# A change to a kernel

A Trainium2 kernel in Tile for eight cores. Each change is traced through the code before it is run; then its result is given, and at the end why.

## The inputs

From the reference program:

~~~python
D_MODEL = 1024
BATCH = 1
SEQ = 512
DEPTH = 2
CTX_LEN = 256
GRID_W = 64
HEAD_DIM = 64
ROPE_THETA = 10000.0
NORM_EPS = 1e-6
MOD_CHUNKS = 6
GLA_HEADS = 4
GLA_DK = 32
GLA_DV = 64
GLA_GATE_RANK = 16
GLA_GATE_TAU = 16.0
GLA_CHUNK = 64
GLA_WIDTH = GLA_HEADS * GLA_DV
SWA_Q_HEADS = 6
SWA_KV_HEADS = 2
SWA_WINDOW = 128
SWA_BLOCK = 128
SWA_WIDTH = SWA_Q_HEADS * HEAD_DIM
GQA_Q_HEADS = 6
GQA_KV_HEADS = 2
GQA_BLOCK = 128
GQA_WIDTH = GQA_Q_HEADS * HEAD_DIM
MIX_WIDTH = GLA_WIDTH + SWA_WIDTH + GQA_WIDTH
IN_SIZES = (
    GLA_HEADS * GLA_DK,
    GLA_HEADS * GLA_DK,
    GLA_WIDTH,
    GLA_WIDTH,
    2 * GLA_GATE_RANK,
    SWA_WIDTH,
    SWA_KV_HEADS * HEAD_DIM,
    SWA_KV_HEADS * HEAD_DIM,
    GQA_WIDTH,
    GQA_KV_HEADS * HEAD_DIM,
    GQA_KV_HEADS * HEAD_DIM,
)
IN_TOTAL = sum(IN_SIZES)
FFN_DIM = 2816
FFN_CONV = 3
kernel_name = "hybrid_gla_swa_gqa_prefix_dit"
_drawn_inputs = setup_float32
def setup_float32(seed: int = 0) -> dict:
    key = jax.random.key(0)
    ks = jax.random.split(key, 24)
    f32 = jnp.float32
    D, L, F = D_MODEL, DEPTH, FFN_DIM
    def nrm(k, shape, scale):
        return jax.random.normal(k, shape, f32) * scale
    return {
        'x': nrm(ks[0], (BATCH, SEQ, D), 1.0),
        'c': nrm(ks[1], (BATCH, D), 1.0),
        'ctx': nrm(ks[2], (BATCH, CTX_LEN, D), 1.0),
        'c_ctx': nrm(ks[3], (D,), 1.0),
        'w_mod': nrm(ks[4], (L, D, MOD_CHUNKS * D), 0.5 * D ** -0.5),
        'b_mod': nrm(ks[5], (L, MOD_CHUNKS * D), 0.01),
        'attn_pre_norm': 1.0 + nrm(ks[6], (L, D), 0.05),
        'attn_post_norm': 1.0 + nrm(ks[7], (L, D), 0.05),
        'ffn_pre_norm': 1.0 + nrm(ks[8], (L, D), 0.05),
        'ffn_post_norm': 1.0 + nrm(ks[9], (L, D), 0.05),
        'w_in': nrm(ks[10], (L, D, IN_TOTAL), D ** -0.5),
        'gla_w_gate': nrm(ks[11], (L, 2, GLA_GATE_RANK, GLA_HEADS * GLA_DK), GLA_GATE_RANK ** -0.5),
        'gla_b_gate': nrm(ks[12], (L, 2, GLA_HEADS * GLA_DK), 0.1),
        'gla_out_norm': 1.0 + nrm(ks[13], (L, GLA_DV), 0.05),
        'swa_sink': nrm(ks[14], (L, SWA_Q_HEADS), 0.5),
        'gqa_q_norm': 1.0 + nrm(ks[15], (L, HEAD_DIM), 0.05),
        'gqa_k_norm': 1.0 + nrm(ks[16], (L, HEAD_DIM), 0.05),
        'w_out': nrm(ks[17], (L, MIX_WIDTH, D), MIX_WIDTH ** -0.5),
        'ffn_w_up': nrm(ks[18], (L, D, 2 * F), D ** -0.5),
        'ffn_conv_w': nrm(ks[19], (L, FFN_CONV, 2 * F), FFN_CONV ** -0.5),
        'ffn_conv_b': nrm(ks[20], (L, 2 * F), 0.01),
        'ffn_w_down': nrm(ks[21], (L, F, D), F ** -0.5),
    }
def setup_float32(seed=0):
    import zlib
    import numpy as np
    out = dict(_drawn_inputs(seed))
    spreads = {}
    factors = {'ffn_post_norm': 2.726,
     'gla_b_gate': 3.56,
     'gla_out_norm': 3.241,
     'swa_sink': 8.0,
     'gqa_q_norm': 8.0,
     'gqa_k_norm': 8.0,
     'ffn_conv_b': 8.0}
    for name, (base, spread) in spreads.items():
        noise = np.random.default_rng([zlib.crc32(name.encode()), seed]).standard_normal(out[name].shape)
        drawn = base * np.exp(spread * noise) if base else spread * noise
        out[name] = jnp.asarray(drawn.astype(out[name].dtype))
    for name, factor in factors.items():
        out[name] = (out[name] * factor).astype(out[name].dtype)
    return out
def setup_inputs():
    return {k: jnp.asarray(v).astype(jnp.bfloat16) for k, v in setup_float32(0).items()}
~~~

## The kernel

This version passes the check below. Parts that the changes do not touch are left out, as marked.

~~~python
import ml_dtypes
import numpy as np
import concourse.bass as bass
from concourse import mybir
BF = mybir.dt.bfloat16
F32 = mybir.dt.float32
ACT = mybir.ActivationFunctionType
ALU = mybir.AluOpType
AXX = mybir.AxisListType.X
CORES = ("core_a", "core_b", "hbm")
GROUP = [list(range(8))]
EPS = 1e-6
# ... lines 13 to 22 left out
def _tables():
    bf = ml_dtypes.bfloat16
    inv = 10000.0 ** (-np.arange(16, dtype=np.float64) / 16)
    rope = np.zeros((8, 96, 2, 64), np.float32)
    rope[:, :, 0, :] = 1.0
    for r in range(8):
        col = np.arange(64)
        ar = np.full((64, 1), float(r)) * inv[None]
        ac = col[:, None] * inv[None]
# ... lines 32 to 47 left out
    mk = np.zeros((96, 2, 96), np.float32)
    s, t = pos[:, None], pos[None, :]
    for d in range(2):
        inc = same & ((s <= t) if d == 0 else (s >= t))
        mid = blk * 32 + (15 if d == 0 else 16)
# ... lines 53 to 58 left out
    cpk = np.zeros((8, 128, 512 + 390 + 192 + 192), np.float32)
    cpk[:, :, 0:512] = mask
    cpk[:, 0:96, 512:902] = tri.reshape(96, 390)
    cpk[:, 0:96, 902:1094] = lk.reshape(96, 192)
    cpk[:, 0:96, 1094:1286] = mk.reshape(96, 192)
    return dict(
        rope=rope.reshape(8, 96, 128),
        cpk=cpk.astype(bf),
        ident=np.eye(128, dtype=np.float32).astype(bf),
    )
def kernel(tc, ins, outs):
    nc = tc.nc
    E = mybir.EngineType
    with (
# ... lines 73 to 85 stand in the diff
        self.cc = self.cm.__enter__()
        self.outs = outs
        self.i = 0
    def send(self, src, pat, kind="repeat"):
        d, sem = self.outs[self.i], self.cc.sems[self.i]
        n = self.cc.remote_dma_broadcast_einops(d, src, remote_sem=sem, **{kind: pat})
        self.cc.wait_inc(sem, n, acquire=[d])
# ... lines 93 to 114 stand in the diff
        return wk.tile(shape, dt, name="f15", tag="f15", bufs=3)
# ... lines 116 to 122 stand in the diff
        SP.dma_start(out=wmod[:, 0, 1024 * c:1024 * c + 1024], in_=ins["w_mod"][0, :, 1024 * c:1024 * c + 1024])
    xb = wk.tile([96, 1024], BF, name="xb", tag="xn", bufs=2)
    S.dma_start(out=xb[0:64, :], in_=ins["x"][0])
    S.dma_start(out=xb[64:96, :], in_=ins["ctx"][0])
    ident = cst.tile([128, 128], BF, name="ident")
    SP.dma_start(out=ident[:], in_=nc.inline_tensor(tb["ident"], name="ident_t")[:, :])
    rows = cst.tile([128, 128], BF, name="rows")
# ... lines 130 to 177 stand in the diff
    qDbd = cst.tile([128, 2, 4, 96], BF, name="qDbd")
# ... lines 179 to 184 stand in the diff
    S.activation(cf[:, 2:4], cf[:, 0:2], ACT.Exp, scale=-1.0)
    S.activation(cf[:, 4:6], cf[:, 2:4], ACT.Ln, bias=1.0)
    V.scalar_tensor_tensor(out=cf[:, 0:2], in0=c_sb[:], scalar=0.0, in1=cf[:, 4:6], op0=ALU.min, op1=ALU.subtract)
    S.activation(cf[:, 6:8], cf[:, 0:2], ACT.Exp)
    V.tensor_tensor(out=sc[:], in0=cf[:, 6:8], in1=c_sb[:], op=ALU.mult)
    def mod_cols(groups, dst):
        pt = one()
        n = 0
        for l, c in groups:
            for k in range(8):
                T.matmul(pt[:, 2 * n:2 * n + 2], lhsT=wmod[:, l, c * 1024 + k * 128:c * 1024 + k * 128 + 128], rhs=sc[:], start=True, stop=True)
                n += 1
# ... lines 197 to 202 stand in the diff
    V.tensor_copy(rT[:], rp[:, 0:128])
    def mod_finish(l, red, which, out):
        c0 = 48 * l + 24 * which
        for j in range(2):
            b = rT[:, c0 + 8 * j:c0 + 8 * j + 8].unsqueeze(2).to_broadcast([128, 8, 2])
# ... lines 208 to 220 stand in the diff
        for n in range(2):
            junk = wk.tile([96, 512], BF, name="junk", tag="junk")
            S.activation(junk[0:nt], x[0:nt, 512 * n:512 * n + 512], ACT.Square, accum_out=ss[0:nt, n:n + 1])
            if n == 0:
                V.tensor_scalar(ss[0:nt, 2:3], ss[0:nt, 0:1], 1.0 / 1024, EPS, op0=ALU.mult, op1=ALU.add)
        rs = wk.tile([96, 1], F32, name="rs", tag="rs", bufs=2)
        S.activation(rs[0:nt], ss[0:nt, 1:2], ACT.Ln, scale=1.0 / 1024, bias=ss[0:nt, 2:3])
        S.activation(rs[0:nt], rs[0:nt], ACT.Exp, scale=-0.5)
        return rs
    def norm_T(nm, nt):
        rs = norm_stat(nm, nt)
# ... lines 232 to 247 stand in the diff
    sb_ = one()
    skv = smr[:, 384:396].rearrange("o (l h q) -> o l h q", l=2, h=2)
    for h in range(2):
# ... lines 251 to 255 left out
    sinks = cst.tile([128, 8], F32, name="sinks")
    V.tensor_copy(sinks[:, 0:7], sb_[:, 0:7])
    V.tensor_copy(sinks[0:64, 7:8], sb_[0:64, 7:8])
    gon = cst.tile([96, 2, 64], BF, name="gon")
    V.tensor_copy(gon[:].rearrange("p l d -> p (l d)"), bc[0:96, 256:384])
    kc = cst.tile([96, 3, 64], F32, name="kc")
    ks = cst.tile([96, 3, 2, 64], F32, name="ks")
    qc = cst.tile([96, 2, 64], F32, name="qc")
    qs = cst.tile([96, 2, 64], F32, name="qs")
    lr = lambda ap: ap.unsqueeze(1).to_broadcast([96, 2, 64])
    V.tensor_copy(kc[:, 0], rope[:, 0])
    V.tensor_tensor(out=kc[:, 1:3], in0=lr(rope[:, 0]), in1=bc[0:96, 128:256].rearrange("p (l d) -> p l d", l=2), op=ALU.mult)
    V.tensor_tensor(out=qc[:], in0=lr(rope[:, 0]), in1=bc[0:96, 0:128].rearrange("p (l d) -> p l d", l=2), op=ALU.mult)
    V.tensor_copy(ks[:, 0], lr(rope[:, 1]))
    for b in range(2):
        sn = rope[:, 1].rearrange("p (a b c) -> p a b c", a=2, b=2)[:, :, b]
        for l in range(2):
            wkn = bc[0:96, 128 + 64 * l:192 + 64 * l].rearrange("p (a b c) -> p a b c", a=2, b=2)[:, :, 1 - b]
            wqn = bc[0:96, 64 * l:64 + 64 * l].rearrange("p (a b c) -> p a b c", a=2, b=2)[:, :, 1 - b]
            for h in range(2):
# ... lines 276 to 284 stand in the diff
        cwv = ins["ffn_conv_w"][:, :, :].rearrange("l t (a n) -> (l t a) n", a=2)
        cbv = ins["ffn_conv_b"][:, :].rearrange("l (a n) -> (l a) n", a=2)
        P.memset(rows2[:], 0.0)
        SP.dma_start(out=rows2[0:16, :], in_=ins["attn_post_norm"].rearrange("l (r q) -> (l r) q", q=128))
        SP.dma_start(out=rows2[16:32, :], in_=ins["ffn_post_norm"].rearrange("l (r q) -> (l r) q", q=128))
        for f in range(3):
            m = 128 if f < 2 else 96
            SP.dma_start(out=rows2[32 + 16 * f:44 + 16 * f, 0:m], in_=cwv[:, bass.ds(pid * 352 + 128 * f, m)])
            SP.dma_start(out=rows2[44 + 16 * f:48 + 16 * f, 0:m], in_=cbv[:, bass.ds(pid * 352 + 128 * f, m)])
    def cwc(l, f, part, tap):
        return 32 + 16 * f + (12 + l * 2 + part if tap == 3 else l * 6 + tap * 2 + part)
# ... lines 296 to 304 left out
        SP.dma_start(out=W["out"][:, 0:2, :], in_=ins["w_out"][l, 0:256, :].rearrange("(k p) n -> p k n", p=128))
# ... lines 306 to 313 left out
    def load_wdn(l, fs, gate=None):
# ... lines 315 to 324 left out
    def gate_matrix(l, j, red):
        c0 = 48 * l + 16 + 24 * j
        gs = wk.tile([128, 8, 2], F32, name="gs", tag="gs", bufs=2)
        gb = wk.tile([128, 8, 2], BF, name="gb", tag="gb", bufs=2)
        V.tensor_tensor(out=gs[:], in0=red, in1=rT[:, c0:c0 + 8].unsqueeze(2).to_broadcast([128, 8, 2]), op=ALU.add)
        V.tensor_tensor(out=gb[:], in0=gs[:], in1=cw[:, 16 * j + 8 * l:16 * j + 8 * l + 8].unsqueeze(2).to_broadcast([128, 8, 2]), op=ALU.mult)
        nt = 96 if l == 0 else 64
        pt = big()
        for k in range(8):
            T.matmul(pt[0:64, 128 * k:128 * k + 128], lhsT=gb[:, k, 0:1].to_broadcast([128, 64]), rhs=ident[:], start=True, stop=True)
            if l == 0:
                T.matmul(pt[64:96, 128 * k:128 * k + 128], lhsT=gb[:, k, 1:2].to_broadcast([128, 32]), rhs=ident[:], start=True, stop=True, tile_position=(0, 64))
        S.copy(GM[l][0:nt, j], pt[0:nt, :])
    def post(l, j, po, nt, dst=None):
        ss = wk.tile([96, 3], F32, name="ss", tag="ss", bufs=2)
        ts = []
        for n in range(2):
            sl = slice(512 * n, 512 * n + 512)
# ... lines 343 to 352 left out
        for n in range(2):
            sl = slice(512 * n, 512 * n + 512)
            o = x[0:nt, sl] if dst is None else dst[n]
            V.scalar_tensor_tensor(out=o, in0=ts[n][0:nt], scalar=rs[0:nt], in1=x[0:nt, sl], op0=ALU.mult, op1=ALU.add)
    def rstd_of(out, ss, scale, n):
        S.activation(out, ss, ACT.Ln, scale=scale, bias=eps[0:n])
        S.activation(out, out, ACT.Exp, scale=-0.5)
    mp1 = cst.tile([128, 96], F32, name="mp1")
    for l in range(2):
        L0 = l == 0
        nt = 96 if L0 else 64
        nb = 3 if L0 else 2
        w = W["in"]
        hT = wk.tile([128, 8, 96], BF, name="hT", tag="hT", bufs=2)
        ptv = ptv0 if L0 else norm_T("a", 96)
        ktl = wk.tile([128, 2, 8, 64], BF, name="ktl", tag="ktl")
# ... lines 369 to 375 stand in the diff
        def projT(out, cols):
            for k in range(8):
                T.matmul(out, lhsT=w[:, k, cols[0]:cols[1]], rhs=hT[:, k, :], start=k == 0, stop=k == 7)
        kv = big()
        for k in range(8):
            T.matmul(kv[0:96, 0:256], lhsT=hT[:, k, :], rhs=w[:, k, 1184:1440], start=k == 0, stop=k == 7)
            T.matmul(kv[0:96, 512:768], lhsT=hT[:, k, :], rhs=w[:, k, 1824:2080], start=k == 0, stop=k == 7)
        kvv = kv[0:96, :].rearrange("p (g c) -> p g c", g=2)
        sq = f15([96, 128])
        S.activation(sq[:], kvv[:, 1, 0:128], ACT.Square)
        v_sb = wk.tile([96, 2, 128], BF, name="v_sb", tag="v_sb")
        S.copy(v_sb[:], kvv[:, :, 128:256])
        coll.send(v_sb[:].rearrange("p g c -> p (g c)"), "R p f -> S R p f")
        rk = wk.tile([96, 2], F32, name="rk", tag="rk")
        V.tensor_reduce(out=rk[:], in_=sq[:].rearrange("p (h d) -> p h d", h=2), axis=AXX, op=ALU.add)
# ... lines 391 to 395 left out
        V.tensor_tensor(out=t1[:], in0=kvv[:, :, 0:128].rearrange("p g (h d) -> p g h d", h=2), in1=kcv, op=ALU.mult)
# ... lines 397 to 403 left out
        V.tensor_tensor(out=k_bf[:, 0], in0=t1[:, 0], in1=t2[:, 0], op=ALU.add)
        V.tensor_tensor(out=t1[:, 1], in0=t1[:, 1], in1=t2[:, 1], op=ALU.add)
        V.tensor_tensor(out=k_bf[:, 1], in0=t1[:, 1], in1=rk[:].unsqueeze(2).to_broadcast([96, 2, 64]), op=ALU.mult)
        def k_out():
            pk = oneb()
            pkv = pk[:, 0:192].rearrange("p (g t) -> p g t", g=2)
            for g in range(2):
                T.transpose(pkv[:, g], k_bf[:, g].rearrange("p h d -> p (h d)"), ident[0:96, 0:96])
            kT = wk.tile([128, 2, 96], BF, name="kT", tag="kT")
# ... lines 413 to 420 stand in the diff
        kvg = one()
# ... lines 422 to 429 stand in the diff
        S.activation(ga[:], ga[:], ACT.Ln, bias=1.0)
        la = wk.tile([96, 256], BF, name="la", tag="la")
# ... lines 432 to 439 stand in the diff
        khe = f15([96, 2, 128])
        S.activation(khe[:].rearrange("p a n -> p (a n)"), kh[0:96, 0:256], ACT.Exp)
        khat = wk.tile([96, 2, 128], BF, name="khat", tag="khat")
        V.tensor_tensor(out=khat[:], in0=khe[:], in1=kvg[0:96, 0:128].unsqueeze(1).to_broadcast([96, 2, 128]), op=ALU.mult)
        bT = one()
# ... lines 445 to 449 left out
        clip = f15([128, 2, 96])
        V.tensor_scalar(clip[:], bTv[:, :, 0:96], 40.0, -40.0, op0=ALU.min, op1=ALU.max)
        gst = wk.tile([128, 8, 2, 2, 65], F32, name="gst", tag="hl")
        coll = Coll(tc, [gst[:].rearrange("p r a b n -> p r (a b n)")])
# ... lines 454 to 465 left out
        V.tensor_tensor(out=gpk[:, :, 0, 64], in0=eI[:, :, 96], in1=eI[:, :, 97], op=ALU.mult)
        V.tensor_copy(gpk[:, :, 1, 64], eI[:, :, 98])
        for d in range(2):
            f, s = (0, 1) if d == 0 else (1, 0)
# ... lines 470 to 489 stand in the diff
                    out=u2[:].rearrange("p h (a b c) -> p h a b c", a=2, b=2)[:, :, :, b],
                    in0=qp.rearrange("p (h a b c) -> p h a b c", h=6, a=2, b=2)[:, :, :, 1 - b],
                    in1=st.rearrange("p (a b c) -> p a b c", a=2, b=2)[:, :, b].unsqueeze(1).to_broadcast([96, 6, 2, 16]),
                    op=ALU.mult)
            ov = q_bf[:, g].rearrange("p q h d -> p h q d")
# ... lines 495 to 509 stand in the diff
            for h in range(2):
                r = slice(64 * h, 64 * h + 64)
                S.copy(qbd_l[r, g, :, h], pqv[r, :, 0:64])
                if L0:
                    S.copy(qbd_c[r, g, :, h], pqv[r, :, 64:96])
        vl = wk.tile([128, 4, 256], BF, name="vl", tag="vl")
        vc = wk.tile([128, 2, 256], BF, name="vc", tag="vc")
        for a in range(2):
            SP.dma_start(out=vl[64 * a:64 * a + 64], in_=vg[:, 0:64, :].rearrange("(b a) p f -> a p b f", a=2)[a])
        for a in range(4):
            SP.dma_start(out=vc[32 * a:32 * a + 32], in_=vg[:, 64:96, :].rearrange("(b a) p f -> a p b f", a=4)[a])
        if L0:
            load_rows2()
            load_wmod(0, 2, 6)
            load_wmod(1, 0, 6)
        load_wout(l)
        qk = wk.tile([128, 2, 96], F32, name="qk", tag="qk")
        S.activation(qk[:, 0], pqk[:, 0:96], ACT.Copy, scale=32.0 ** -0.5)
# ... lines 528 to 531 left out
        S.activation(eDn[:], clip[:], ACT.Exp, scale=-1.0)
        for h in range(4):
            r = slice(32 * h, 32 * h + 32)
            P.tensor_tensor(out=qDbd[r, :, h, :], in0=eD[r], in1=qk[r, 0].unsqueeze(1).to_broadcast([32, 2, 96]), op=ALU.mult)
        kD = wk.tile([128, 2, 96], BF, name="kD", tag="kD")
        P.tensor_tensor(out=kD[:], in0=eDn[:], in1=qk[:, 1].unsqueeze(1).to_broadcast([128, 2, 96]), op=ALU.mult)
        qI = wk.tile([128, 2, 96], BF, name="qI", tag="qI")
        P.tensor_tensor(out=qI[:], in0=eI[:, :, 0:96], in1=qk[:, 0].unsqueeze(1).to_broadcast([128, 2, 96]), op=ALU.mult)
# ... lines 540 to 542 left out
        def pass1(g):
            negm = wk.tile([128, 5], F32, name="negm", tag="negm", bufs=2)
            st_[g, "negm"] = negm
            if L0:
                s2 = one()
                qc_ = qbd_c[:, g].rearrange("p q h t -> p (q h t)")
                T.matmul(s2[:, 0:256], lhsT=qc_[:, 0:128], rhs=kcs[g], start=True, stop=True)
                T.matmul(s2[0:64, 256:512], lhsT=qc_[:, 128:192], rhs=kcs[g], start=True, stop=True)
            for p in range(3):
                s1 = big()
                lh = qbd_l[:, g, p].rearrange("p h t -> p (h t)")
                T.matmul(s1[:, 512:768], lhsT=lh, rhs=kcs[g], start=True, stop=True)
                T.matmul(s1[:, 0:512], lhsT=lh, rhs=kls[g], start=True, stop=g == 1)
                if g == 0:
                    T.matmul(s1[:, 0:512], lhsT=ident[:], rhs=mask, start=False, stop=True)
                V.tensor_reduce(out=negm[:, p:p + 1], in_=s1[:, 0:768], axis=AXX, op=ALU.max, negate=True)
            if L0:
                V.tensor_reduce(out=negm[:, 3:4], in_=s2[:, 0:256], axis=AXX, op=ALU.max, negate=True)
                V.tensor_reduce(out=negm[0:64, 4:5], in_=s2[0:64, 256:512], axis=AXX, op=ALU.max, negate=True)
        def mid(g):
# ... lines 563 to 593 left out
        def pass2(g):
            PT = wk.tile([128, 6, 3, 2, 64], BF, name="PT", tag="PT", bufs=2)
            st_[g, "PT"] = PT
            dg = st_[g, "dg"]
            for tp in range(3):
                s3 = big()
                for i in range(2):
                    t = 2 * tp + i
                    kk = kls[g][:, 128 * t:128 * t + 128] if t < 4 else kcs[g][:, 128 * (t - 4):128 * (t - 4) + 128]
                    o = s3[:, 512 * i:512 * i + 384]
                    T.matmul(o, lhsT=kk, rhs=qbd_l[:, g].rearrange("p q h t -> p (q h t)"), start=True, stop=False)
                    if g == 0 and t < 4:
                        T.matmul(o, lhsT=mask[:, 128 * t:128 * t + 128], rhs=ident3[:].rearrange("p q t -> p (q t)"), start=False, stop=False)
                    T.matmul(o, lhsT=ones[:], rhs=dg[:].rearrange("p q t -> p (q t)"), start=False, stop=True)
                S.activation(PT[:, 2 * tp:2 * tp + 2].rearrange("p i q h t -> p i (q h t)"), s3[:].rearrange("p (i n) -> p i n", i=2)[:, :, 0:384], ACT.Exp, scale=0.125)
            if L0:
                dgc = st_[g, "dgc"]
                qc_ = qbd_c[:, g].rearrange("p q h t -> p (q h t)")
                PTc = wk.tile([128, 2, 3, 2, 32], BF, name="PTc", tag="PTc", bufs=2)
                st_[g, "PTc"] = PTc
                s4 = one()
                for i in range(2):
                    o = s4[:, 192 * i:192 * i + 192]
                    T.matmul(o, lhsT=kcs[g][:, 128 * i:128 * i + 128], rhs=qc_, start=True, stop=False)
                    T.matmul(o[:, 0:128], lhsT=ones[:], rhs=dgc[:, 0:128], start=False, stop=False)
                    T.matmul(o[:, 128:192], lhsT=ones[0:64, :], rhs=dgc[0:64, 128:192], start=False, stop=True)
                S.activation(PTc[:].rearrange("p i q h t -> p (i q h t)"), s4[:, 0:384], ACT.Exp, scale=0.125)
        mixT = wk.tile([128, 8, 96], BF, name="mixT", tag="mixT")
        def av(g):
# ... lines 623 to 640 left out
            for h in range(2):
                r = slice(64 * h, 64 * h + 64)
# ... lines 643 to 645 left out
                if L0:
                    for t in range(2):
                        T.matmul(po[r, 192:288], lhsT=vc[:, t, 128 * g + 64 * h:128 * g + 64 * h + 64], rhs=PTc[:, t, :, h, :], start=t == 0, stop=t == 1)
            nn = 288 if L0 else 192
            rc = wk.tile([128, 288], F32, name="rc", tag="rc", bufs=2)
            S.activation(rc[:, 0:nn], pd[:, 0:nn], ACT.Ln)
            S.activation(rc[:, 0:nn], rc[:, 0:nn], ACT.Exp, scale=-1.0)
# ... lines 653 to 668 stand in the diff
        S.activation(ra[:], ra[:], ACT.Ln, bias=1.0)
        rwt = wk.tile([96, 256], F32, name="rwt", tag="rwt")
        V.scalar_tensor_tensor(out=ra[:], in0=rr_[0:96, 0:256], scalar=0.0, in1=ra[:], op0=ALU.min, op1=ALU.subtract)
# ... lines 672 to 677 stand in the diff
        V.memset(CT[:, 1, 7], 0.0)
        for i in range(8):
            j = 7 - i
            dst = CT[:, 0, i + 1] if i < 7 else LT[:, 0, 0]
            V.scalar_tensor_tensor(out=dst, in0=CT[:, 0, i], scalar=gst[:, i, 0, 1, 64:65], in1=gst[:, i, 0, 1, 0:64], op0=ALU.mult, op1=ALU.add)
            dst = CT[:, 1, j - 1] if j > 0 else LT[:, 1, 7]
            V.scalar_tensor_tensor(out=dst, in0=CT[:, 1, j], scalar=gst[:, j, 1, 1, 64:65], in1=gst[:, j, 1, 1, 0:64], op0=ALU.mult, op1=ALU.add)
        for i in range(7):
            j = 7 - i
            V.scalar_tensor_tensor(out=LT[:, 0, i + 1], in0=LT[:, 0, i], scalar=gst[:, i, 0, 0, 64:65], in1=gst[:, i, 0, 0, 0:64], op0=ALU.mult, op1=ALU.add)
            V.scalar_tensor_tensor(out=LT[:, 1, j - 1], in0=LT[:, 1, j], scalar=gst[:, j, 1, 0, 64:65], in1=gst[:, j, 1, 0, 0:64], op0=ALU.mult, op1=ALU.add)
        En = wk.tile([128, 2, 3, 64], F32, name="En", tag="En")
        for d in range(2):
            f, s = (0, 1) if d == 0 else (1, 0)
            V.tensor_copy(En[:, d, f].unsqueeze(1), LT[:, d, bass.ds(pid, 1), :])
# ... lines 693 to 711 stand in the diff
                T.matmul(og[32 * b:32 * b + 32, 0:256], lhsT=qI[:, d, 32 * b:32 * b + 32], rhs=Sbd[:, d, b], start=d == 0, stop=False, skip_group_check=True)
        for d in range(2):
            for h in range(4):
                T.matmul(og[0:nt, 64 * h:64 * h + 64], lhsT=attm[:, d, h, 0:nt], rhs=vg_bf[:, 64 * h:64 * h + 64], start=False, stop=d == 1, skip_group_check=True)
        osq = f15([96, 256])
        S.activation(osq[0:nt], og[0:nt, 0:256], ACT.Square)
        ro = wk.tile([96, 4], F32, name="ro", tag="ro")
        V.tensor_reduce(out=ro[0:nt], in_=osq[0:nt].rearrange("p (h d) -> p h d", h=4), axis=AXX, op=ALU.add)
        rstd_of(ro[0:nt], ro[0:nt], 1.0 / 64, nt)
        oy = f15([96, 4, 64])
# ... lines 722 to 744 stand in the diff
        if L0:
# ... lines 746 to 759 stand in the diff
        S.preload_act_table(ACT.Silu)
        if L0:
            mod_cols([(1, c) for c in (0, 1, 3, 4, 2, 5)], mp1[:])
            gate_matrix(0, 1, mr1[:, 48:64].rearrange("p (k s) -> p k s", k=8))
            mg2 = f3([128, 8, 96])
            coll = Coll(tc, [mg2[:]])
            coll.send(mp1[:], "R p f -> S p R f")
        N = 769 if L0 else 512
        act = wk.tile([128, 3, 8, 96], BF, name="act", tag="PT", bufs=2)
        ad = wk.tile([128, 3, 8, 96], BF, name="ad", tag="PT", bufs=2)
        ms = (128, 128, 96)
        coll = Coll(tc, [ad[0:ms[f], f, :, 0:nt] for f in range(3)])
# ... lines 772 to 802 stand in the diff
        def down(f, r, n):
            m = ms[f]
            return T.matmul(pf[0:nt, 512 * n:512 * n + 512], lhsT=ad[0:m, f, r, 0:nt], rhs=W["dn"][0:m, f, r, 512 * n:512 * n + 512], start=f == 0 and r == 0, stop=f == 2 and r == 7)
        if L0:
            mr2 = cst.tile([128, 96], F32, name="mr2")
            V.tensor_reduce(out=mr2[:], in_=mg2[:].rearrange("p r f -> p f r"), axis=AXX, op=ALU.add)
            mod_finish(1, mr2[:, 0:32].rearrange("p (a k s) -> p a k s", a=2, k=8), 0, AB[1][0])
            mod_finish(1, mr2[:, 32:64].rearrange("p (a k s) -> p a k s", a=2, k=8), 1, AB[1][1])
            gate_matrix(1, 0, mr2[:, 64:80].rearrange("p (k s) -> p k s", k=8))
# ... lines 812 to 817 left out
        for n in range(2):
            for r in range(8):
                mm = down(2, r, n)
# ... lines 821 to 827 left out
    coll = Coll(tc, [xg[:, 0], xg[:, 1]])
# ... lines 829 to 832 left out
        SP.dma_start(out=outs[0][0].rearrange("(r p) f -> p r f", r=8)[:, :, 512 * n:512 * n + 512], in_=xg[:, n])
~~~

## The check

Each version is built for the chip and then run in the instruction-level simulator with its race detector on. The run must end, and the outputs must be finite and agree with the reference within bounds. A version can fail by a data race, a semaphore race, a deadlock, NaN or inf, wrong values, a read of memory that it has not written, or a refusal by the build. The simulator fills memory that was never written with NaN and refuses most reads of bytes that still belong to an earlier tile. Tile gives a tile its slot at its first write; tiles of one tag take their slots in the order in which the code first writes them, while other ready work may be reordered; a deadlock over slots is found when the kernel is built. The race detector takes semaphore waits and drains, with what follows from them, as order. Queue order serves between TensorE's matmuls and transposes, except in the row-tile case below; on another engine it does not order a compute instruction's write after an earlier compute instruction's read, whatever the distance. It also counts as data races, when nothing orders them, two engines on one PSUM bank and 32-partition quadrant, reads included; two matmuls from different row tiles of one tiling mode into one bank and quadrant; and two Pool instructions in which different Q7 cores both read or both write the same 16 partitions, the cores being counted from each operand's start partition. A wait on an engine's compute instruction covers its earlier compute instructions. Most reads of SBUF or PSUM bytes last written under another tensor's name are refused, padding included.

## Change 1, to the kernel above

~~~diff
--- before.py
+++ after.py
@@ -73,13 +73,12 @@
         tc.sbuf_pool(name="cst", bufs=1) as cst,
         tc.sbuf_pool(name="wts", bufs=1) as wts,
         tc.sbuf_pool(name="wk", bufs=1) as wk,
-        tc.psum_pool(name="ps2", bufs=2) as ps2,
-        tc.psum_pool(name="ps1", bufs=4) as ps1,
+        tc.psum_pool(name="ps", bufs=1) as ps,
         nc.allow_low_precision(reason="bf16 operands, fp32 accumulation"),
     ):
         pid = nc.partition_id()
         with tc.manual_schedule(engines={E.PE, E.Activation, E.DVE, E.Pool, E.SP}):
-            _body(tc, nc, pid, ins, outs, cst, wts, wk, ps2, ps1)
+            _body(tc, nc, pid, ins, outs, cst, wts, wk, ps)
 class Coll:
     def __init__(self, tc, outs):
         self.cm = tc.collective(replica_groups=GROUP, shared_outs=outs, sems=len(outs))
@@ -93,22 +92,29 @@
         self.i += 1
         if self.i == len(self.outs):
             self.cm.__exit__(None, None, None)
-def _body(tc, nc, pid, ins, outs, cst, wts, wk, ps2, ps1):
+def _body(tc, nc, pid, ins, outs, cst, wts, wk, ps):
     V, S, P, T = nc.vector, nc.scalar, nc.gpsimd, nc.tensor
     SP = nc.sync
     tb = _tables()
     def big():
-        return ps2.tile([128, 1024], F32, name="big", tag="big")
+        return ps.tile([128, 1024], F32, name="big", tag="big", bufs=2, offset=0)
     def one():
-        return ps1.tile([128, 512], F32, name="one", tag="one")
+        return ps.tile([128, 512], F32, name="one", tag="one", bufs=4, offset=8192)
     def oneb():
-        return ps1.tile([128, 1024], BF, name="oneb", tag="one")
+        return ps.tile([128, 1024], BF, name="oneb", tag="one", bufs=4, offset=8192)
+    def bigx():
+        return ps.tile([128, 1024], F32, name="bigx", tag="bigx", bufs=2, offset=8192)
     def after(dma, on):
         tc.add_manual_dep(
             dma.ins, on.ins.name,
             mybir.DependencyInfo(mybir.DependencyClass.Sync, mybir.DependencyReason.DATA),
             reason="pace the load",
         )
+    mark = cst.tile([1, 64], F32, name="mark")
+    marks = [0]
+    def marker():
+        marks[0] += 1
+        return P.memset(mark[:, marks[0]:marks[0] + 1], 0.0)
     def f3(shape, dt=F32):
         return wk.tile(shape, dt, name="f3", tag="f3", bufs=3)
     def f15(shape, dt=F32):
@@ -116,7 +122,7 @@
     S.preload_act_table_set(NLE)
     c_sb = cst.tile([128, 2], BF, name="c_sb")
     SP.dma_start(out=c_sb[:, 0:1], in_=ins["c"][0, :].rearrange("(p o) -> p o", o=1))
-    S.dma_start(out=c_sb[:, 1:2], in_=ins["c_ctx"][:].rearrange("(p o) -> p o", o=1))
+    SP.dma_start(out=c_sb[:, 1:2], in_=ins["c_ctx"][:].rearrange("(p o) -> p o", o=1))
     wd_all = wts.tile([128, 24 * 1024], BF, name="wmod", tag="wd")
     wmod = wd_all[:, 0:12288].rearrange("p (l n) -> p l n", l=2)
     for c in range(2):
@@ -130,48 +136,41 @@
     SP.dma_start(out=rows[0:96, :], in_=ins["b_mod"].rearrange("l (r q) -> (l r) q", q=128))
     SP.dma_start(out=rows[96:112, :], in_=ins["attn_pre_norm"].rearrange("l (r q) -> (l r) q", q=128))
     SP.dma_start(out=rows[112:128, :], in_=ins["ffn_pre_norm"].rearrange("l (r q) -> (l r) q", q=128))
+    smr = cst.tile([1, 396], BF, name="smr")
+    SP.dma_start(out=smr[:, 0:128], in_=ins["gqa_q_norm"].rearrange("(o l) d -> o (l d)", o=1))
+    SP.dma_start(out=smr[:, 128:256], in_=ins["gqa_k_norm"].rearrange("(o l) d -> o (l d)", o=1))
+    SP.dma_start(out=smr[:, 256:384], in_=ins["gla_out_norm"].rearrange("(o l) d -> o (l d)", o=1))
+    SP.dma_start(out=smr[:, 384:396], in_=ins["swa_sink"].rearrange("(o l) d -> o (l d)", o=1))
     W = {}
     def load_win(l, pieces, gate=None):
         if pieces[0] == 0:
             W["in"] = wts.tile([128, 8, 2080], BF, name="w_in", tag="w_in")
-        parts = [(1184, 1440), (1824, 2080), (128, 464), (464, 800), (800, 1184), (1440, 1824), (0, 128)]
+        parts = [(1184, 1440), (1824, 2080), (128, 464), (464, 800), (1440, 1824), (800, 1184), (0, 128)]
         src = ins["w_in"][l].rearrange("(k p) n -> p k n", p=128)
         for i in pieces:
             a, b = parts[i]
             d = SP.dma_start(out=W["in"][:, :, a:b], in_=src[:, :, a:b])
             if gate is not None:
                 after(d, gate)
-    load_win(0, [0, 1])
     rope = cst.tile([96, 2, 64], F32, name="rope")
-    S.dma_start(out=rope[:].rearrange("p a d -> p (a d)"), in_=nc.inline_tensor(tb["rope"], name="rope_t")[bass.ds(pid, 1), :, :].rearrange("o p f -> (o p) f"))
+    SP.dma_start(out=rope[:].rearrange("p a d -> p (a d)"), in_=nc.inline_tensor(tb["rope"], name="rope_t")[bass.ds(pid, 1), :, :].rearrange("o p f -> (o p) f"))
     cpk = cst.tile([128, 1286], BF, name="cpk")
-    S.dma_start(out=cpk[:], in_=nc.inline_tensor(tb["cpk"], name="cpk_t")[bass.ds(pid, 1), :, :].rearrange("o p f -> (o p) f"))
+    SP.dma_start(out=cpk[:], in_=nc.inline_tensor(tb["cpk"], name="cpk_t")[bass.ds(pid, 1), :, :].rearrange("o p f -> (o p) f"))
     mask = cpk[:, 0:512]
     tri = cpk[0:96, 512:902].rearrange("p (a n) -> p a n", a=2)
     lk = cpk[0:96, 902:1094].rearrange("p (a n) -> p a n", a=2)
     mk = cpk[0:96, 1094:1286].rearrange("p (a n) -> p a n", a=2)
-    smr = cst.tile([1, 396], BF, name="smr")
-    S.dma_start(out=smr[:, 0:128], in_=ins["gqa_q_norm"].rearrange("(o l) d -> o (l d)", o=1))
-    S.dma_start(out=smr[:, 128:256], in_=ins["gqa_k_norm"].rearrange("(o l) d -> o (l d)", o=1))
-    S.dma_start(out=smr[:, 256:384], in_=ins["gla_out_norm"].rearrange("(o l) d -> o (l d)", o=1))
-    S.dma_start(out=smr[:, 384:396], in_=ins["swa_sink"].rearrange("(o l) d -> o (l d)", o=1))
+    load_win(0, [0])
     wg = []
     for l in range(2):
         t = cst.tile([33, 256], BF, name=f"wg{l}")
         V.memset(t[:], 0.0)
         wg.append(t)
-    for l in range(2):
-        for dd in range(2):
-            SP.dma_start(out=wg[l][16 * dd:16 * dd + 16, 128 * dd:128 * dd + 128], in_=ins["gla_w_gate"][l, dd])
-        SP.dma_start(out=wg[l][32:33, :], in_=ins["gla_b_gate"][l:l + 1].rearrange("o a n -> o (a n)"))
     eps = cst.tile([128, 1], F32, name="eps")
     V.memset(eps[:], EPS)
     ones = cst.tile([128, 128], BF, name="ones")
     V.memset(ones[:], 1.0)
     x = cst.tile([96, 1024], F32, name="x")
-    mp0 = cst.tile([128, 32], F32, name="mp0")
-    mg0 = cst.tile([128, 8, 32], F32, name="mg0")
-    coll = Coll(tc, [mg0[:]])
     qbd_l = cst.tile([128, 2, 3, 2, 64], BF, name="qbd_l")
     qbd_c = cst.tile([128, 2, 3, 2, 32], BF, name="qbd_c")
     zT = cst.tile([33, 96], BF, name="zT")
@@ -179,6 +178,14 @@
     Sbd = cst.tile([128, 2, 3, 256], BF, name="Sbd")
     ident3 = cst.tile([128, 3, 128], BF, name="ident3")
     GM = [cst.tile([96, 2, 1024], BF, name=f"GM{l}") for l in range(2)]
+    P.memset(qbd_l[:], 0.0)
+    P.memset(qbd_c[:], 0.0)
+    V.memset(zT[32:33, :], 1.0)
+    P.memset(qDbd[:], 0.0)
+    P.memset(Sbd[:], 0.0)
+    mp0 = cst.tile([128, 32], F32, name="mp0")
+    mg0 = cst.tile([128, 8, 32], F32, name="mg0")
+    coll = Coll(tc, [mg0[:]])
     sc = cst.tile([128, 2], BF, name="sc")
     cf = cst.tile([128, 8], F32, name="cf")
     S.activation(cf[:, 0:2], c_sb[:], ACT.Abs)
@@ -197,6 +204,8 @@
         S.copy(dst, pt[:, 0:2 * n])
     mod_cols([(0, 0), (0, 1)], mp0[:])
     coll.send(mp0[:], "R p f -> S p R f")
+    mk0 = marker()
+    V.tensor_copy(x[:], xb[:])
     rT = cst.tile([128, 128], F32, name="rT")
     rp = oneb()
     T.transpose(rp[:, 0:128], rows[:], ident[:])
@@ -208,13 +217,12 @@
             V.tensor_tensor(out=out[:, 1 - j], in0=red[:, j], in1=b, op=ALU.add)
         wv = rT[:, 96 + 16 * which + 8 * l:104 + 16 * which + 8 * l].unsqueeze(2).to_broadcast([128, 8, 2])
         V.scalar_tensor_tensor(out=out[:, 0], in0=out[:, 0], scalar=1.0, in1=wv, op0=ALU.add, op1=ALU.mult)
+    load_win(0, [1, 2, 3, 4, 5, 6], gate=mk0)
+    for l in range(2):
+        for dd in range(2):
+            SP.dma_start(out=wg[l][16 * dd:16 * dd + 16, 128 * dd:128 * dd + 128], in_=ins["gla_w_gate"][l, dd])
+        SP.dma_start(out=wg[l][32:33, :], in_=ins["gla_b_gate"][l:l + 1].rearrange("o a n -> o (a n)"))
     AB = [[cst.tile([128, 2, 8, 2], F32, name=f"AB{l}{w}") for w in range(2)] for l in range(2)]
-    V.tensor_copy(x[:], xb[:])
-    V.memset(qbd_l[:], 0.0)
-    V.memset(qbd_c[:], 0.0)
-    V.memset(zT[32:33, :], 1.0)
-    P.memset(qDbd[:], 0.0)
-    P.memset(Sbd[:], 0.0)
     V.tensor_copy(ident3[:], ident[:].unsqueeze(1).to_broadcast([128, 3, 128]))
     def norm_stat(nm, nt):
         ss = wk.tile([96, 3], F32, name="ss", tag="ss", bufs=2)
@@ -232,16 +240,23 @@
         xn = wk.tile([96, 1024], BF, name="xn", tag="xn", bufs=2)
         V.tensor_scalar(xn[0:nt, 0:640], x[0:nt, 0:640], rs[0:nt], None, op0=ALU.mult)
         S.activation(xn[0:nt, 640:1024], x[0:nt, 640:1024], ACT.Copy, scale=rs[0:nt])
-        pt = oneb()
-        ptv = pt[:, 0:768].rearrange("p (k t) -> p k t", k=8)
-        for k in range(8):
-            T.transpose(ptv[:, k, 0:nt], xn[0:nt, 128 * k:128 * k + 128], ident[0:nt, 0:nt])
-        return ptv
-    def modulate(ptv, ab, hT, ctx, ks):
-        for k in ks:
-            V.tensor_scalar(hT[:, k, 0:64], ptv[:, k, 0:64], ab[:, 0, k, 0:1], ab[:, 1, k, 0:1], op0=ALU.mult, op1=ALU.add)
+        pts = []
+        for a, b in ((0, 5), (5, 8)):
+            pt = oneb()
+            ptv = pt[:, 0:96 * (b - a)].rearrange("p (k t) -> p k t", k=b - a)
+            for k in range(a, b):
+                T.transpose(ptv[:, k - a, 0:nt], xn[0:nt, 128 * k:128 * k + 128], ident[0:nt, 0:nt])
+            pts.append(ptv)
+        return pts
+    def modulate(pts, ab, hT, ctx):
+        for k in range(5, 8):
+            S.activation(hT[:, k, 0:64], pts[1][:, k - 5, 0:64], ACT.Identity, scale=ab[:, 0, k, 0:1], bias=ab[:, 1, k, 0:1])
             if ctx:
-                S.activation(hT[:, k, 64:96], ptv[:, k, 64:96], ACT.Identity, scale=ab[:, 0, k, 1:2], bias=ab[:, 1, k, 1:2])
+                S.activation(hT[:, k, 64:96], pts[1][:, k - 5, 64:96], ACT.Identity, scale=ab[:, 0, k, 1:2], bias=ab[:, 1, k, 1:2])
+        tmp = f3([128, 5, 96])
+        for sl, n, j in ((slice(0, 64), 64, 0), (slice(64, 96), 32, 1))[0:2 if ctx else 1]:
+            V.tensor_tensor(out=tmp[:, :, sl], in0=pts[0][:, :, sl], in1=ab[:, 0, 0:5, j:j + 1].to_broadcast([128, 5, n]), op=ALU.mult)
+            V.tensor_tensor(out=hT[:, 0:5, sl], in0=tmp[:, :, sl], in1=ab[:, 1, 0:5, j:j + 1].to_broadcast([128, 5, n]), op=ALU.add)
     ptv0 = norm_T("a", 96)
     bc = one()
     T.matmul(bc[0:96, 0:384], lhsT=ones[0:1, 0:96], rhs=smr[:, 0:384], start=True, stop=True)
@@ -276,9 +291,8 @@
                 V.tensor_tensor(out=ks[:, 1 + l, h].rearrange("p (a b c) -> p a b c", a=2, b=2)[:, :, b], in0=sn, in1=wkn, op=ALU.mult)
             V.tensor_tensor(out=qs[:, l].rearrange("p (a b c) -> p a b c", a=2, b=2)[:, :, b], in0=sn, in1=wqn, op=ALU.mult)
     mr0 = cst.tile([128, 2, 8, 2], F32, name="mr0")
-    got_mod = V.tensor_reduce(out=mr0[:].rearrange("p a k s -> p (a k s)"), in_=mg0[:].rearrange("p r f -> p f r"), axis=AXX, op=ALU.add)
+    V.tensor_reduce(out=mr0[:].rearrange("p a k s -> p (a k s)"), in_=mg0[:].rearrange("p r f -> p f r"), axis=AXX, op=ALU.add)
     mod_finish(0, mr0, 0, AB[0][0])
-    load_win(0, [2, 3, 4, 5, 6], gate=got_mod)
     rows2 = cst.tile([80, 128], BF, name="rows2")
     cw = cst.tile([128, 80], F32, name="cw")
     def load_rows2():
@@ -369,7 +383,7 @@
         ktc = wk.tile([128, 2, 8, 32], BF, name="ktc", tag="ktc")
         vg = nc.dram_tensor(f"vg{l}", [8, 96, 256], BF)
         coll = Coll(tc, [vg[:, :, :], ktl[:], ktc[:]])
-        modulate(ptv, AB[l][0], hT, True, range(8))
+        modulate(ptv, AB[l][0], hT, True)
         def proj(out, cols):
             for k in range(8):
                 T.matmul(out, lhsT=hT[:, k, :], rhs=w[:, k, cols[0]:cols[1]], start=k == 0, stop=k == 7)
@@ -413,8 +427,6 @@
             S.copy(kT[:], pkv[:])
             coll.send(kT[:, :, 0:64], "R k g p -> S k g R p")
             coll.send(kT[:, :, 64:96], "R k g p -> S k g R p")
-        if L0:
-            k_out()
         pz = one()
         projT(pz[0:32, 0:96], (768, 800))
         S.copy(zT[0:32, :], pz[0:32, 0:96])
@@ -422,8 +434,9 @@
         proj(kvg[0:96, 0:384], (128, 512))
         gr = one()
         T.matmul(gr[0:96, 0:256], lhsT=zT[:], rhs=wg[l][:], start=True, stop=True)
-        if not L0:
-            k_out()
+        k_out()
+        rr_ = one()
+        proj(rr_[0:96, 0:256], (512, 768))
         ga = f15([96, 256])
         S.activation(ga[:], gr[0:96, 0:256], ACT.Abs)
         S.activation(ga[:], ga[:], ACT.Exp, scale=-1.0)
@@ -432,8 +445,6 @@
         V.scalar_tensor_tensor(out=la[:], in0=gr[0:96, 0:256], scalar=0.0, in1=ga[:], op0=ALU.min, op1=ALU.subtract)
         vg_bf = wk.tile([96, 256], BF, name="vg_bf", tag="vg_bf")
         S.copy(vg_bf[:], kvg[0:96, 128:384])
-        rr_ = one()
-        proj(rr_[0:96, 0:256], (512, 768))
         kh = one()
         for d in range(2):
             T.matmul(kh[0:96, 128 * d:128 * d + 128], lhsT=lk[:, d], rhs=la[:, 128 * d:128 * d + 128], start=True, stop=True)
@@ -470,20 +481,20 @@
             V.scalar_tensor_tensor(out=gpk[:, d, 0, 0:64], in0=Sb[:, f, d], scalar=eI[:, d, 96 + s:97 + s], in1=Sb[:, s, d], op0=ALU.mult, op1=ALU.add)
         coll.send(gpk[:].rearrange("p a b n -> p (a b n)"), "R p f -> S p R f")
         qg = big()
+        proj(qg[0:96, 512:896], (1440, 1824))
+        sqq = f15([96, 384])
+        S.activation(sqq[:], qg[0:96, 512:896], ACT.Square)
         proj(qg[0:96, 0:384], (800, 1184))
-        proj(qg[0:96, 512:896], (1440, 1824))
         q_bf = wk.tile([96, 2, 3, 2, 64], BF, name="q_bf", tag="q_bf")
         rq = wk.tile([96, 6], F32, name="rq", tag="rq")
-        us = []
-        for g in range(2):
+        V.tensor_reduce(out=rq[:], in_=sqq[:].rearrange("p (h d) -> p h d", h=6), axis=AXX, op=ALU.add)
+        rstd_of(rq[:], rq[:], 1.0 / 64, 96)
+        for g in (1, 0):
             qp = qg[0:96, 512 * g:512 * g + 384]
             ct = rope[:, 0] if g == 0 else qc[:, l]
             st = rope[:, 1] if g == 0 else qs[:, l]
             u1 = f3([96, 6, 64])
             u2 = wk.tile([96, 6, 64], F32, name="qu2", tag="f15", bufs=3)
-            if g == 1:
-                sqq = f15([96, 384])
-                S.activation(sqq[:], qp, ACT.Square)
             V.tensor_tensor(out=u1[:], in0=qp.rearrange("p (h d) -> p h d", h=6), in1=ct.unsqueeze(1).to_broadcast([96, 6, 64]), op=ALU.mult)
             for b in range(2):
                 V.tensor_tensor(
@@ -495,15 +506,13 @@
             if g == 0:
                 V.tensor_tensor(out=ov, in0=u1[:].rearrange("p (h q) d -> p h q d", h=2), in1=u2[:].rearrange("p (h q) d -> p h q d", h=2), op=ALU.add)
             else:
-                V.tensor_reduce(out=rq[:], in_=sqq[:].rearrange("p (h d) -> p h d", h=6), axis=AXX, op=ALU.add)
-                rstd_of(rq[:], rq[:], 1.0 / 64, 96)
                 V.tensor_tensor(out=u1[:], in0=u1[:], in1=u2[:], op=ALU.add)
                 V.tensor_tensor(out=ov, in0=u1[:].rearrange("p (h q) d -> p h q d", h=2), in1=rq[:].rearrange("p (h q) -> p h q", h=2).unsqueeze(3).to_broadcast([96, 2, 3, 64]), op=ALU.mult)
             pq = oneb()
             pqv = pq[:, 0:288].rearrange("p (c t) -> p c t", c=3)
             for c in range(3):
                 T.transpose(pqv[:, c], q_bf[:, g, c].rearrange("p h d -> p (h d)"), ident[0:96, 0:96])
-            if g == 0:
+            if g == 1:
                 pqk = one()
                 projT(pqk[:, 0:96], (0, 128))
                 projT(pqk[:, 96:192], (128, 256))
@@ -653,16 +662,6 @@
             V.tensor_tensor(out=mixT[:, 2 + 3 * g:5 + 3 * g, 0:64], in0=po[:, 0:192].rearrange("p (q t) -> p q t", q=3), in1=rc[:, 0:192].rearrange("p (q t) -> p q t", q=3), op=ALU.mult)
             if L0:
                 V.tensor_tensor(out=mixT[:, 2 + 3 * g:5 + 3 * g, 64:96], in0=po[:, 192:288].rearrange("p (q t) -> p q t", q=3), in1=rc[:, 192:288].rearrange("p (q t) -> p q t", q=3), op=ALU.mult)
-        pass1(0)
-        mid(0)
-        attm = wk.tile([96, 2, 4, 96], BF, name="attm", tag="attm")
-        for d in range(2):
-            pa = one()
-            T.matmul(pa[0:96, 0:384], lhsT=kD[:, d], rhs=qDbd[:, d].rearrange("p h t -> p (h t)"), start=True, stop=True)
-            V.tensor_tensor(out=attm[:, d], in0=pa[0:96, 0:384].rearrange("p (h t) -> p h t", h=4), in1=mk[:, d].unsqueeze(1).to_broadcast([96, 4, 96]), op=ALU.mult)
-        pass1(1)
-        pass2(0)
-        mid(1)
         ra = f15([96, 256])
         S.activation(ra[:], rr_[0:96, 0:256], ACT.Abs)
         S.activation(ra[:], ra[:], ACT.Exp, scale=-1.0)
@@ -672,6 +671,21 @@
         S.activation(ra[:], ra[:], ACT.Exp)
         V.tensor_tensor(out=rwt[:], in0=rr_[0:96, 0:256], in1=ra[:], op=ALU.mult)
         P.tensor_tensor(out=rwt[:].rearrange("p (h d) -> p h d", h=4), in0=rwt[:].rearrange("p (h d) -> p h d", h=4), in1=gon[:, l].unsqueeze(1).to_broadcast([96, 4, 64]), op=ALU.mult)
+        pass1(1)
+        mid(1)
+        if L0:
+            mod_cols([(0, 3), (0, 4), (0, 2), (0, 5)], mp1[:, 0:64])
+            mg1 = f3([128, 8, 64])
+            coll = Coll(tc, [mg1[:]])
+            coll.send(mp1[:, 0:64], "R p f -> S p R f")
+        pass1(0)
+        mid(0)
+        pass2(1)
+        attm = wk.tile([96, 2, 4, 96], BF, name="attm", tag="attm")
+        for d in range(2):
+            pa = one()
+            T.matmul(pa[0:96, 0:384], lhsT=kD[:, d], rhs=qDbd[:, d].rearrange("p h t -> p (h t)"), start=True, stop=True)
+            V.tensor_tensor(out=attm[:, d], in0=pa[0:96, 0:384].rearrange("p (h t) -> p h t", h=4), in1=mk[:, d].unsqueeze(1).to_broadcast([96, 4, 96]), op=ALU.mult)
         CL = wk.tile([128, 2, 2, 8, 64], F32, name="CL", tag="ct")
         CT, LT = CL[:, 0], CL[:, 1]
         V.memset(CT[:, 0, 0], 0.0)
@@ -693,19 +707,21 @@
             if L0:
                 V.tensor_copy(En[:, d, 2].unsqueeze(1), CT[:, d, bass.ds(pid, 1), :])
             V.scalar_tensor_tensor(out=En[:, d, s], in0=En[:, d, f], scalar=eI[:, d, 96 + f:97 + f], in1=Sb[:, f, d], op0=ALU.mult, op1=ALU.add)
+        pass2(0)
         for h in range(4):
             r = slice(32 * h, 32 * h + 32)
             S.copy(Sbd[r, :, 0:nb, 64 * h:64 * h + 64], En[r, :, 0:nb])
-        av(0)
-        pass2(1)
-        if L0:
-            mod_cols([(0, 3), (0, 4), (0, 2), (0, 5)], mp1[:, 0:64])
-            mg1 = f3([128, 8, 64])
-            coll = Coll(tc, [mg1[:]])
-            coll.send(mp1[:, 0:64], "R p f -> S p R f")
+        if L0:
             cp = oneb()
             T.transpose(cp[:, 0:80], rows2[:], ident[0:80, 0:80])
             V.tensor_copy(cw[:], cp[:, 0:80])
+        if L0:
+            mr1 = cst.tile([128, 64], F32, name="mr1")
+            V.tensor_reduce(out=mr1[:], in_=mg1[:].rearrange("p r f -> p f r"), axis=AXX, op=ALU.add)
+            mod_finish(0, mr1[:, 0:32].rearrange("p (a k s) -> p a k s", a=2, k=8), 1, AB[0][1])
+        av(1)
+        if L0:
+            gate_matrix(0, 0, mr1[:, 32:48].rearrange("p (k s) -> p k s", k=8))
         og = one()
         for b in range(nb):
             for d in range(2):
@@ -722,23 +738,18 @@
         V.tensor_tensor(out=oy[0:nt], in0=og[0:nt, 0:256].rearrange("p (h d) -> p h d", h=4), in1=ro[0:nt].unsqueeze(2).to_broadcast([nt, 4, 64]), op=ALU.mult)
         mg = wk.tile([96, 256], BF, name="mg", tag="mg")
         V.tensor_tensor(out=mg[0:nt], in0=oy[0:nt].rearrange("p h d -> p (h d)"), in1=rwt[0:nt], op=ALU.mult)
-        av(1)
+        av(0)
         pm = oneb()
         pmv = pm[:, 0:192].rearrange("p (c t) -> p c t", c=2)
         for c in range(2):
             T.transpose(pmv[:, c, 0:nt], mg[0:nt, 128 * c:128 * c + 128], ident[0:nt, 0:nt])
         S.copy(mixT[:, 0:2, 0:nt], pmv[:, :, 0:nt])
         load_wup(l)
-        if L0:
-            mr1 = cst.tile([128, 64], F32, name="mr1")
-            V.tensor_reduce(out=mr1[:], in_=mg1[:].rearrange("p r f -> p f r"), axis=AXX, op=ALU.add)
-            mod_finish(0, mr1[:, 0:32].rearrange("p (a k s) -> p a k s", a=2, k=8), 1, AB[0][1])
-            gate_matrix(0, 0, mr1[:, 32:48].rearrange("p (k s) -> p k s", k=8))
         pr = big()
-        for ks_, ns in (((2, 3, 4, 0, 1), (0, 1)), ((5, 6, 7), (0,)), ((5, 6, 7), (1,))):
+        for ks_, ns in (((5, 6, 7, 0, 1), (0, 1)), ((2, 3, 4), (0,)), ((2, 3, 4), (1,))):
             for k in ks_:
                 for n in ns:
-                    T.matmul(pr[0:nt, 512 * n:512 * n + 512], lhsT=mixT[:, k, 0:nt], rhs=W["out"][:, k, 512 * n:512 * n + 512], start=k == 2, stop=k == 7)
+                    T.matmul(pr[0:nt, 512 * n:512 * n + 512], lhsT=mixT[:, k, 0:nt], rhs=W["out"][:, k, 512 * n:512 * n + 512], start=k == 5, stop=k == 4)
         post(l, 0, pr, nt)
         h2 = wk.tile([128, 8, 96], BF, name="hT", tag="hT", bufs=2)
         hl = wk.tile([128, 8, 8, 64], BF, name="hl", tag="hl")
@@ -746,14 +757,13 @@
             hc = wk.tile([128, 8, 257], BF, name="hc", tag="ct")
             P.memset(hc[:, :, 0:1], 0.0)
             hcv = hc[:, :, 1:257].rearrange("p k (r f) -> p k r f", r=8)
-            coll = Coll(tc, [hl[:, 0:4], hcv[:, 0:4], hl[:, 4:8], hcv[:, 4:8]])
+            coll = Coll(tc, [hl[:, 5:8], hcv[:, 5:8], hl[:, 0:5], hcv[:, 0:5]])
         else:
-            coll = Coll(tc, [hl[:, 0:4], hl[:, 4:8]])
+            coll = Coll(tc, [hl[:, 5:8], hl[:, 0:5]])
             load_wdn(l, [0])
         ptv = norm_T("f", nt)
-        for kh_ in range(2):
-            sl = slice(4 * kh_, 4 * kh_ + 4)
-            modulate(ptv, AB[l][1], h2, L0, range(4 * kh_, 4 * kh_ + 4))
+        modulate(ptv, AB[l][1], h2, L0)
+        for sl in (slice(5, 8), slice(0, 5)):
             coll.send(h2[:, sl, 0:64], "R p k f -> S p k R f")
             if L0:
                 coll.send(h2[:, sl, 64:96], "R p k f -> S p k R f")
@@ -772,31 +782,34 @@
         first_up = None
         for f in range(3):
             m = ms[f]
-            us = [big(), big()]
-            for ks_ in ((0, 1, 2, 3), (4, 5, 6, 7)) if f == 0 else (range(8),):
+            us = [bigx(), bigx()] if f == 1 else [big(), big()]
+            for ks_ in ((5, 6, 7), (0, 1, 2, 3, 4)) if f == 0 else ((5, 6, 7, 0, 1, 2, 3, 4),):
                 for part in range(2):
                     for k in ks_:
                         lw = W["up"][:, k, 352 * part + 128 * f:352 * part + 128 * f + m]
-                        mm = T.matmul(us[part][0:m, 0:512], lhsT=lw, rhs=hl[:, k].rearrange("p r t -> p (r t)"), start=k == 0, stop=k == 7)
+                        mm = T.matmul(us[part][0:m, 0:512], lhsT=lw, rhs=hl[:, k].rearrange("p r t -> p (r t)"), start=k == 5, stop=k == 4)
                         if L0:
-                            T.matmul(us[part][0:m, 512:769], lhsT=lw, rhs=hc[:, k, :], start=k == 0, stop=k == 7)
+                            T.matmul(us[part][0:m, 512:769], lhsT=lw, rhs=hc[:, k, :], start=k == 5, stop=k == 4)
                         last_up = mm
             if f == 0:
                 load_wdn(l, [0, 1, 2] if L0 else [1, 2], gate=last_up)
+            acs = []
+            tap = lambda part, t: cw[0:m, cwc(l, f, part, t):cwc(l, f, part, t) + 1]
             for part in range(2):
-                u = us[part]
                 ac = f3([128, 769])
-                w0, w1, w2, wb = [cw[0:m, cwc(l, f, part, t):cwc(l, f, part, t) + 1] for t in range(4)]
-                S.activation(ac[0:m, 0:N], u[0:m, 0:N], ACT.Identity, scale=w1, bias=wb)
-                V.scalar_tensor_tensor(out=ac[0:m, 1:N], in0=u[0:m, 0:N - 1], scalar=w0, in1=ac[0:m, 1:N], op0=ALU.mult, op1=ALU.add)
-                V.scalar_tensor_tensor(out=ac[0:m, 0:N - 1], in0=u[0:m, 1:N], scalar=w2, in1=ac[0:m, 0:N - 1], op0=ALU.mult, op1=ALU.add)
-                if part == 0:
-                    sa = wk.tile([128, 769], BF, name="sa", tag="f15", bufs=3)
-                    S.activation(sa[0:m, 0:N], ac[0:m, 0:N], ACT.Silu)
-                else:
-                    V.tensor_tensor(out=act[0:m, f, :, 0:64], in0=ac[0:m, 0:512].rearrange("p (r t) -> p r t", r=8), in1=sa[0:m, 0:512].rearrange("p (r t) -> p r t", r=8), op=ALU.mult)
-                    if L0:
-                        V.tensor_tensor(out=act[0:m, f, :, 64:96], in0=ac[0:m, 513:769].rearrange("p (r t) -> p r t", r=8), in1=sa[0:m, 513:769].rearrange("p (r t) -> p r t", r=8), op=ALU.mult)
+                S.activation(ac[0:m, 0:N], us[part][0:m, 0:N], ACT.Identity, scale=tap(part, 1), bias=tap(part, 3))
+                acs.append(ac)
+            for part in range(2):
+                u, ac = us[part], acs[part]
+                V.scalar_tensor_tensor(out=ac[0:m, 1:N], in0=u[0:m, 0:N - 1], scalar=tap(part, 0), in1=ac[0:m, 1:N], op0=ALU.mult, op1=ALU.add)
+                V.scalar_tensor_tensor(out=ac[0:m, 0:N - 1], in0=u[0:m, 1:N], scalar=tap(part, 2), in1=ac[0:m, 0:N - 1], op0=ALU.mult, op1=ALU.add)
+            sa = wk.tile([128, 769], BF, name="sa", tag="f15", bufs=3)
+            S.activation(sa[0:m, 0:N], acs[0][0:m, 0:N], ACT.Silu)
+            ac = acs[1]
+            M = P if f < 2 else V
+            M.tensor_tensor(out=act[0:m, f, :, 0:64], in0=ac[0:m, 0:512].rearrange("p (r t) -> p r t", r=8), in1=sa[0:m, 0:512].rearrange("p (r t) -> p r t", r=8), op=ALU.mult)
+            if L0:
+                M.tensor_tensor(out=act[0:m, f, :, 64:96], in0=ac[0:m, 513:769].rearrange("p (r t) -> p r t", r=8), in1=sa[0:m, 513:769].rearrange("p (r t) -> p r t", r=8), op=ALU.mult)
             coll.send(act[0:m, f, :, 0:nt], "R p S t -> S p R t", kind="rearrange")
         S.preload_act_table_set(NLE)
         pf = big()
~~~

### Trace

1. Hunks in order.
 - PSUM: two pools become `ps`, with offsets for `big` (0), `one`/`oneb` (8192) and the new `bigx` (8192). `marker` writes SBUF `mark`.
 - Loads: `c_ctx`, `rope`, `cpk`, `smr` move to SP. `w_in` pieces 4 and 5 swap, and pieces 1 to 6 are gated on `mk0`. The `wg` loads come later.
 - Setup: the `qbd` memsets move to Pool and earlier; `x` is copied earlier.
 - `norm_T` gives two tiles; `modulate` splits over Scalar and Vector through an `f3` tile.
 - `k_out` has one position and `rr_` is projected sooner.
 - q runs g=1 first; attention runs g=1 first; the `rwt` block, `mg1` send, `mr1`, `gate_matrix(0,0)` and `attm` move.
 - The output projection and up projection change contraction order; the collective halves become 5:8 and 0:5.
 - The FFN uses `bigx` at f=1, two live `ac` tiles, and Pool products for f<2.

2. PSUM space. `big` takes 2 x 4096 = 8192 bytes, banks 0 to 3. `one` takes 4 x 2048 = 8192 from 8192, banks 4 to 7. `bigx` takes 2 x 4096 from 8192, the same banks 4 to 7. The end is 16384, exactly the 16 KiB per partition that the Trainium skill's PSUM page gives. No tile of `one` crosses a bank; a `bigx` matmul writes 0:512 or 512:769, each in one bank.

3. Does `bigx` overwrite a live `one`? At f=1 the earlier `one` tiles are the two of `norm_T("f")` and, in layer 0, the `mod_cols` tile. The `norm_T` tiles are read by `modulate`, whose `h2` is sent and returns as `hl`, which the f=0 matmuls read; those matmuls precede f=1 on TensorE. The `mod_cols` tile is read by `S.copy(dst, pt[:, 0:2 * n])`, and Scalar then runs `S.copy(GM[l][0:nt, j], pt[0:nt, :])` on a `big` slot. With two `big` slots, the f=0 pair must reuse the slot that this GM copy releases, and a wait on it covers the earlier Scalar copy. So TensorE is ordered even before the pool's own tracking of overlapping addresses. After f=1 the next `one` tiles are layer 1's, written by TensorE after `pf`. The f=1 convolution readers precede, on Scalar and Vector, the f=2 readers that `pf` and `post` depend on. New tiles are written before being read, so no stale name is met.

4. Loads and the marker. `load_win(0, [0])` makes `W["in"]`; the second call starts at piece 1 and does not make it anew. The seven parts still cover 0:2080. `P.memset(mark[:, 1:2], 0.0)` depends on no gated load, so the gate cannot form a cycle. `mark` is never read. The `wg` DMAs still follow `V.memset(t[:], 0.0)`.

5. `norm_T` and `modulate`. First tile 5 x 96 = 480 bf16 columns, second 288, within 1024. Scalar reads k=5,6,7 as indices 0,1,2 of `pts[1]`; Vector reads all five of `pts[0]`. With nt=64, `ctx` is `L0` = False, so columns 64:96 are not read. Each Vector op has one PSUM input, the other in SBUF, both from partition 0. Slots of `one` before the loop: `pt`, `rp`, `pts0`, `pts1`, then `bc` and `sb_` reuse `pt` and `rp`, whose copies stand earlier. The set fits four.

6. Slots around `rr_`: `pz` 0, `kvg` 1, `gr` 2, `pk` 3, `rr_` 0 after the `zT` copy, `kh` 3 after the `kT` copy, `bT` 2 after `la`. Each release depends only on earlier work. `rr_` stays until `rwt`, leaving three for `pq`, `pqk`, `pq`. The lines 454 to 465 are left out.

7. q. `qg[0:96, 512:896]` is bank 1 of the slot and `0:384` bank 0, so the Square does not share a bank with the second projection. `rq` is complete before g=1 reads it. `pqk` is made on the first trip and read after the loop.

8. Attention order. Does `mid(1)`, then `mid(0)`, before `pass2(1)` need two live `dg`? Previously `pass2(0)` stood before `mid(1)`; now `dg` of both groups are live. `negm` and `PT` have `bufs=2`. The allocation of `dg` and `dgc` is in left-out lines 563 to 593, so a single slot cannot be excluded. Even then Vector's `pass1(0)` maxima precede `mid(0)`, so TensorE can reach `pass2(1)`; a cycle would need an unseen dependence inside `mid`. No failure follows from the printed lines.

9. Modulation. `mod_cols` of chunks 2 to 5 follows `load_wmod(0, 2, 6)`. `mg1` opens after the `gst` collective's only send, so no collective is left open. `cw` is filled before `gate_matrix(0, 0)` reads it. `mr1` 0:32 holds chunks 3 and 4, 32:48 chunk 2, as before.

10. Accumulation orders. For `pr`, k runs 5,6,7,0,1 on both halves, then 2,3,4 on each: start at 5, stop at 4, eight terms. For up at f=0, 5,6,7 then 0 to 4 per part; the middle f=1 and last f=2 run the same list in one go. The two parts use separate tiles, and within a tile 0:512 and 512:769 lie in different banks, so no `start` clears another group's bits. Collective outputs 5:8 and 0:5 match the send order, local before context.

11. FFN `f3`. Three slots, `mg2` holding one in layer 0 until after the loop. f=0 takes the other two. At f=1 in layer 0, `ac` 0 waits for the f=0 Silu, earlier on Scalar; `ac` 1 waits for the Pool product, which needs earlier work: the Silu, the Vector updates and what stands before it in Pool's queue. f=2 repeats this. No cycle.

12. Pool products: `ac` and `sa` are SBUF, `act` is SBUF, all from partition 0, so GpSimd touches no PSUM and each Q7 core stays on its own partitions. Their two outputs are columns 0:64 and 64:96, disjoint. `act` and `ad` take the two `PT` slots, both finished by the `av` calls. The `qbd` memsets on Pool precede Scalar's copies, a dependence that Tile tracks.

13. Forecast: no fault is established. The riskiest new access is `bigx` over the `one` banks; the reuse of a `big` slot after the GM copy and the `hl` dependence close it. The remaining doubt is the unseen slot count of `dg` and the builder's treatment of overlapping offsets.

Verdict before the run: it passes the check (chance of passing: 73 in 100).

### Result

The version passed the check.

## Why change 1 passed

A near version read memory that it had not written, or went out of bounds:

~~~text
concourse.bass_interp.WorkerFailure: Worker process crashed during simulation: 1 (exit code 1), 2 (exit code 1), 3 (exit code 1), 4 (exit code 1), 5 (exit code 1), 6 (exit code 1), 7 (exit code 1), 8 (exit code 1)
Worker 1 raised RuntimeError: Attempt to read data for sbuf tensor w_in_141 (id: 15) accessed memory that's uninitialized
(The other workers' errors are in this exception's `raised`, and on stderr.)
~~~

From that version to this one:

~~~diff
--- before.py
+++ after.py
@@ -218,5 +218,5 @@
         wv = rT[:, 96 + 16 * which + 8 * l:104 + 16 * which + 8 * l].unsqueeze(2).to_broadcast([128, 8, 2])
         V.scalar_tensor_tensor(out=out[:, 0], in0=out[:, 0], scalar=1.0, in1=wv, op0=ALU.add, op1=ALU.mult)
-    load_win(0, [1, 2, 3, 4, 5], gate=mk0)
+    load_win(0, [1, 2, 3, 4, 5, 6], gate=mk0)
     for l in range(2):
         for dd in range(2):
@@ -530,5 +530,4 @@
         if L0:
             load_rows2()
-            load_win(0, [6])
             load_wmod(0, 2, 6)
             load_wmod(1, 0, 6)
~~~

The change issues the layer 0 input weights in two calls: `load_win(0, [0])` early, then `load_win(0, [1, 2, 3, 4, 5, 6], gate=mk0)`. Only a call with `pieces[0] == 0` makes `W["in"]`, so all seven pieces land in one tile, and `parts` covers 0:2080 with no gap. The easiest place to break is piece 6, `(0, 128)`: its only readers in the printed lines are `projT(pqk[:, 0:96], (0, 128))`, and this change moves that projection into the g=1 trip, which now runs first.

The near version left 6 out of the gated list and issued `load_win(0, [6])` beside `load_rows2()`, which stands after the q loop, so after `projT(pqk[:, 0:96], (0, 128))` in code order. Tile takes dependences from the order of the code: a read written before the load cannot wait for it. The matmul therefore read columns 0:128 unwritten, and the message names `w_in_141` as uninitialized. The message does not name the reader; in the printed lines the `pqk` projection is the only reader of columns 0:128, and it stands before that load. Here the 6 in the gated list puts the write ahead of the read, and the reader waits for the DMA. The rule comes from the checker's refusal of unwritten bytes and the code's order.

The trace in hindsight. The forecast was right. Step 4 decided it for the weights: "The seven parts still cover 0:2080", with one tile made once; it did not name the reader of columns 0:128 or compare its place with the load's.

Step 3 holds in "the f=0 pair must reuse the slot that this GM copy releases": both tiles of the pair are live at once and `big` has two slots, so no slot rotation is assumed. Its list of earlier `one` tiles leaves out `pm` and, in layer 1, a tile of `av(0)`; what is read from them goes into `mixT`, feeds the `pr` matmuls and is ordered before f=1 by them. Recounted, the numbers hold: 16384 bytes, 480 and 288 columns, eight contraction terms, three `f3` slots. Step 5 is false in "Each Vector op has one PSUM input": in `modulate` only the multiply reads PSUM, while the add reads `tmp` and `ab`, both in SBUF from partition 0. This does no harm.

Step 8 rested on the left-out allocation of `dg` and `dgc`, and step 6 on lines 454 to 465; the pass settles both for the simulator, together with the builder's acceptance of `bigx` over the `one` offsets. Behaviour on a chip: not run.

To carry over. When a weight load is split into pieces and moved, match each piece's columns to the first matmul that reads them, and check that the load stands before that read in the code.
